# A change to a kernel

A Trainium2 kernel in raw Bass. Each change is traced through the code before it is run; then its result is given, and at the end why.

## The inputs

From the reference program:

~~~python
D_MODEL = 1024
BATCH = 1
SEQ = 512
DEPTH = 2
N_A_LAYERS = DEPTH // 2
N_B_LAYERS = DEPTH - N_A_LAYERS
D_FF = 2816
RMS_EPS = 1e-6
RWKV_HEAD_DIM = 64
RWKV_HEADS = D_MODEL // RWKV_HEAD_DIM
D_DECAY_LORA = 64
D_AAA_LORA = 64
D_MV_LORA = 32
D_GATE_LORA = 64
GN_EPS = 64e-5
DIL_GROUPS = ((128, 1), (512, 4), (2048, 16))
N_GROUPS = len(DIL_GROUPS)
ATTN_HEAD_DIM = 64
ATTN_HEADS = D_MODEL // ATTN_HEAD_DIM
Q_WIDTH = N_GROUPS * ATTN_HEADS * ATTN_HEAD_DIM
NEG_INF = -1e30
kernel_name = "rwkv7_yoco_dilated_macaron"
_drawn_inputs = setup_inputs
def setup_inputs(seed: int = 0) -> dict:
    key = jax.random.key(seed)
    ks = iter(jax.random.split(key, 40))
    f32 = jnp.float32
    D, F, NA, NB = D_MODEL, D_FF, N_A_LAYERS, N_B_LAYERS
    H, N = RWKV_HEADS, RWKV_HEAD_DIM
    def nrm(shape, scale):
        return jax.random.normal(next(ks), shape, f32) * scale
    def gain(shape):
        return 1.0 + nrm(shape, 0.02)
    def unif(shape, lo, hi):
        return jax.random.uniform(next(ks), shape, f32, lo, hi)
    return {
        "x": nrm((BATCH, SEQ, D), 1.0),
        "ffn_norm": gain((DEPTH, 2, D)),
        "ffn_w_in": nrm((DEPTH, 2, D, 2 * F), D ** -0.5),
        "ffn_w_out": nrm((DEPTH, 2, F, D), F ** -0.5),
        "mix_norm": gain((DEPTH, D)),
        "rwkv_mu": unif((NA, 6, D), 0.0, 1.0),
        "rwkv_w_rkv": nrm((NA, 3, D, D), D ** -0.5),
        "rwkv_w0": unif((NA, D), -5.0, -1.0),
        "rwkv_w1": nrm((NA, D, D_DECAY_LORA), D ** -0.5),
        "rwkv_w2": nrm((NA, D_DECAY_LORA, D), 0.1 * D_DECAY_LORA ** -0.5),
        "rwkv_a0": nrm((NA, D), 0.1),
        "rwkv_a1": nrm((NA, D, D_AAA_LORA), D ** -0.5),
        "rwkv_a2": nrm((NA, D_AAA_LORA, D), 0.5 * D_AAA_LORA ** -0.5),
        "rwkv_v0": 1.0 + nrm((NA - 1, D), 0.1),
        "rwkv_v1": nrm((NA - 1, D, D_MV_LORA), D ** -0.5),
        "rwkv_v2": nrm((NA - 1, D_MV_LORA, D), 0.5 * D_MV_LORA ** -0.5),
        "rwkv_g1": nrm((NA, D, D_GATE_LORA), D ** -0.5),
        "rwkv_g2": nrm((NA, D_GATE_LORA, D), D_GATE_LORA ** -0.5),
        "rwkv_k_k": 0.85 + nrm((NA, D), 0.05),
        "rwkv_k_a": 1.0 + nrm((NA, D), 0.05),
        "rwkv_r_k": nrm((NA, H, N), 0.1),
        "rwkv_ln_w": gain((NA, D)),
        "rwkv_ln_b": nrm((NA, D), 0.02),
        "rwkv_w_o": nrm((NA, D, D), D ** -0.5),
        "kv_norm": gain((D,)),
        "w_kv": nrm((D, 2 * Q_WIDTH), D ** -0.5),
        "k_norm": gain((N_GROUPS, ATTN_HEAD_DIM)),
        "attn_w_q": nrm((NB, D, Q_WIDTH), D ** -0.5),
        "q_norm": gain((NB, N_GROUPS, ATTN_HEAD_DIM)),
        "attn_w_o": nrm((NB, ATTN_HEADS * ATTN_HEAD_DIM, D), (ATTN_HEADS * ATTN_HEAD_DIM) ** -0.5),
    }
def setup_inputs(seed=0):
    import zlib
    import numpy as np
    out = dict(_drawn_inputs(seed))
    spreads = {}
    factors = {'ffn_norm': 3.323,
     'mix_norm': 2.884,
     'rwkv_w1': 8.0,
     'rwkv_w2': 8.0,
     'rwkv_k_k': 3.06,
     'rwkv_ln_w': 5.329,
     'rwkv_ln_b': 5.223,
     'kv_norm': 8.0,
     'k_norm': 8.0,
     'q_norm': 8.0}
    for name, (base, spread) in spreads.items():
        noise = np.random.default_rng([zlib.crc32(name.encode()), seed]).standard_normal(out[name].shape)
        drawn = base * np.exp(spread * noise) if base else spread * noise
        out[name] = __import__('jax').numpy.asarray(drawn.astype(out[name].dtype))
    for name, factor in factors.items():
        out[name] = (out[name] * factor).astype(out[name].dtype)
    return out
~~~

## The kernel

This version passes the check below. Parts that the changes do not touch are left out, as marked.

~~~python
from contextlib import ExitStack
import numpy as np
import concourse.bass as bass
from concourse import mybir
F32 = mybir.dt.float32
F32R = mybir.dt.float32r
ALU = mybir.AluOpType
ACT = mybir.ActivationFunctionType
AX = mybir.AxisListType
BF16 = mybir.dt.bfloat16
NEG = -1e30
P = 128
SLOTS = 4
LEAD = SLOTS - 1
# ... lines 15 to 17 left out
ORDER = """
    open+0.0 gs+0.5 yhi-2.0 amb+1.0 ub+1.1 join+0.5 xs+0.5 uk+1.0 yt-1.0 amb+1.1 flip+0.5 amk+1.0 uk+1.1 inv+0.5
    u+0.0 lift+1.0 odd+1.0 ysum-1.0 ycen-1.0 us+0.0 s+0.0 ktp+1.0 state+0.0 gs+1.0 decay+0.1 z+0.1 xs+1.0 zs+0.1
    ktok+1.0 amk+1.1 u+0.1 flip+1.0 s+0.1 us+0.1 inv+1.0 state+0.1 lift+1.1 z+0.2 ysq-1.0 zs+0.2 zwza+2.0 decay+0.2
    u+0.2 gs+1.1 join+1.1 yvar-1.0 us+0.2 xs+1.1 tw+2.0 s+0.2 flip+1.1 state+0.2 pscan+2.0 dec+2.0 decay+0.3 z+0.3
    kkp+2.0 zs+0.3 inv+1.1 pscan+2.1 u+0.3 ta+2.0 lift+1.2 s+0.3 kk+2.0 us+0.3 undec+2.0 gs+1.2 tk+2.0 state+0.3
    join+1.2 ara+2.0 decay+0.4 z+0.4 btp+1.0 xs+1.2 zs+0.4 kp+2.0 btok+1.0 u+0.4 kka+2.0 flip+1.2 us+0.4 s+0.4
    inv+1.2 root-1.0 state+0.4 zs+0.5 rk+2.0 lift+1.3 arr+2.0 decay+0.5 z+0.5 pend+2.0 u+0.5 gs+1.3 ynorm-1.0
    uscan+2.0 us+0.5 join+1.3 s+0.5 ytp-1.0 state+0.5 uscan+2.1 z+0.6 xs+1.3 bsp+2.0 flip+1.3 ys-1.0 bvp-1.0 inv+1.3
# ... lines 27 to 32 stand in the diff
        place, n = entry.split(".")
        at = max(place.find("+"), place.find("-"))
        order.append((place[:at], int(place[at:]), int(n)))
    steps = []
# ... lines 37 to 43 stand in the diff
    for k in range(2):
        steps.insert(steps.index(("zs", pairs - 1, 1)), ("wolo", pairs - 1, k))
    last = max(steps.index(("s", pairs - 1, chunks - 1)), steps.index(("gp", pairs - 2, 0)))
    steps[last + 1:last + 1] = [("wop", pairs - 1, k) for k in range(2)]
    steps[steps.index(("ylo", pairs - 1, 0))] = ("ylast", pairs - 1, 0)
    return steps
def build(nc, a, out, lo=0, upto=99):
    x_in = a["x"]
    _, T, D = x_in.shape
    KT = D // P
    FF = a["ffn_w_out"].shape[2]
    FT = FF // P
    TB = T // P
    EPS = 1e-6
    GROUPS = FT // 2
    G_CHUNKS = KT // 2
    FFN_CHUNKS = GROUPS * G_CHUNKS + FT
    assert T == 512 and D == 1024 and FT % 2 == 0 and GROUPS % 2 == 1 and (FT - 2) % SLOTS == 0
    ctx = ExitStack()
    with ctx:
# ... lines 64 to 67 left out
        GN_EPS = 64e-5
        psum = ctx.enter_context(nc.psum_tensor("bank", [P, 8, 512], F32))
        bank = [psum[:, i, :] for i in range(8)]
        def tensors(stack, **shapes):
# ... lines 72 to 77 stand in the diff
            head_ind=((KT, 2 * KT), F32))
        (w_raw,) = tensors(ctx, w_raw=((SLOTS, CHUNK), F32))
        with ExitStack() as c:
            units, bk, inv_x = tensors(
                c, units=((2, 2, NC, 2 * CH), F32), bk=((2, NC, 2, CH), F32), inv_x=((2, 256), F32))
        w_lo, square, ssq, rstd, diag = tensors(
            ctx, w_lo=((SLOTS, CHUNK), F32R), square=((2, T), F32), ssq=((T,), F32), rstd=((T,), F32),
            diag=((TB, P), F32))
        with ExitStack() as c:
            xg_hi, xg_lo, hid_hi, hid_lo, gate, up = tensors(
                c, xg_hi=((KT, T), F32R), xg_lo=((KT, T), F32R), hid_hi=((FT, T), F32R), hid_lo=((FT, T), F32R),
                gate=((2, T), F32), up=((2, T), F32))
        with ExitStack() as c:
# ... lines 91 to 110 stand in the diff
                c, k_all=((KT, T), F32), r_all=((KT, T), F32), v2=((KT, NC, CH), F32), lora_u=((2, T), F32),
                lora2=((2, D), F32))
        NG = a["k_norm"].shape[0]
        HEADS = D // HD
        with ExitStack() as c:
            with ExitStack() as c1:
                tensors(c1, xg_place=((2 * KT, T), F32))
            with ExitStack() as c2:
                values, probs, probs_t = tensors(
                    c2, values=((2, NG, TB, P), F32), probs=((2, 2, 2, 2 * P), F32), probs_t=((2, 2, 4, P), F32))
            with ExitStack() as c3:
                (spread_w,) = tensors(c3, spread_w=((2, 2, TB, 2, HD), F32))
            _, q_all = tensors(c, xg_again=((2 * KT, T), F32), q_all=((KT, NG, T), F32))
# ... lines 124 to 153 left out
        for i, (name, _) in enumerate(vectors):
# ... lines 155 to 158 left out
        PAR_QK = len(vectors) * KT
        PAR_EXT = PAR_QK + 2 * NG
        h_ready = sem("h_ready")
        lora_landed = sem("lora_landed")
        rwkv_const = sem("rwkv_const")
        lora_summed = sem("lora_summed")
        lora_gate_added = sem("lora_gate_added")
        sq_summed = sem("sq_summed")
        lora_ready = sem("lora_ready")
# ... lines 168 to 170 left out
        mix_lo_ready = sem("mix_lo_ready")
        projected = sem("projected")
        projection_copied = sem("projection_copied")
# ... lines 174 to 177 left out
        EVENTS = dict(
# ... lines 179 to 181 left out
            state=NC - 1, y=NC, yt=1, gn=6, ysq=1, root=1, bv=1, y_hi=1, y_lo=1)
        S = {name: sem(f"rwkv_{name}") for name in EVENTS}
        squared, norm_summed, norm_root, norm_inv = [sem(n) for n in ("squared", "norm_summed", "norm_root", "norm_inv")]
        v_even_copied, v_odd_copied, sel_ready, resets_ready = [sem(n) for n in (
# ... lines 186 to 195 left out
        w_lo_ready = sem("w_lo_ready")
        w_used = sem("w_used")
# ... lines 198 to 236 left out
        def load_chunk(sp, c, halves, i=None, step=0):
            s = c % SLOTS
            if i is not None or c >= SLOTS:
                sp.wait_ge(w_lo_ready, plus(c - SLOTS + 1, i, step))
# ... lines 241 to 248 left out
        def split_hi(act, c, i=None, step=0):
            s = c % SLOTS
            for h in range(2):
                act.wait_ge(w_landed[s][h], plus((c // SLOTS + 1) * 16, i, step * 16 // SLOTS))
            if i is not None or c >= SLOTS:
                act.wait_ge(w_used, plus(c - SLOTS + 1, i, step))
            act.activation(w_hi[:, s, :], w_raw[:, s, :], ACT.Copy).then_inc(w_hi_ready, 1)
        def split_lo(pool, c, i=None, step=0):
            s = c % SLOTS
            pool.wait_ge(w_hi_ready, plus(c + 1, i, step))
            pool.tensor_tensor(w_lo[:, s, :], w_raw[:, s, :], w_hi[:, s, :].bitcast(F32),
                               ALU.subtract).then_inc(w_lo_ready, 1)
# ... lines 261 to 268 left out
        def split_lo_run(pool, c, n):
            if n >= 2 * SLOTS:
                with pool.Fori(0, n // SLOTS) as i:
                    for u in range(SLOTS):
                        split_lo(pool, c + u, i, SLOTS)
                c, n = c + n // SLOTS * SLOTS, n % SLOTS
            for u in range(n):
                split_lo(pool, c + u)
        def products(pe, o, s, w0, x_hi, x_lo, start, stop):
            hi, lo = w_hi[:, s, w0:w0 + P], w_lo[:, s, w0:w0 + P]
            pe.matmul(o, hi, x_hi, start=start, stop=False)
            pe.matmul(o, hi, x_lo, start=False, stop=False)
            return pe.matmul(o, lo, x_hi, start=False, stop=stop)
        def products_turned(pe, o, s, w0, x_hi, x_lo, start, stop):
            hi, lo = w_hi[:, s, w0:w0 + 512], w_lo[:, s, w0:w0 + 512]
            pe.matmul(o, x_hi, hi, start=start, stop=False)
            pe.matmul(o, x_lo, hi, start=False, stop=False)
            return pe.matmul(o, x_hi, lo, start=False, stop=stop)
        def place(ph, m):
            return ph["order"].index(m)
        def update_dve(dve, ph):
            u, p, st = ph["update"], ph["prep"], ph["stat"]
            def new_x(i):
# ... lines 292 to 296 left out
                if i == KT - 1:
                    dve.wait_ge(w_used, ph["c0"])
                elif ph["order"] == IN_ORDER:
                    dve.wait_ge(out_done, ph["outs"] + i + 1)
                elif i == 3:
                    dve.wait_ge(w_used, ph["c0"] - G_CHUNKS)
# ... lines 303 to 339 left out
        def update_act(act, ph):
            u, p, st = ph["x"], ph["prep"], ph["stat"]
            for i, m in enumerate(ph["order"]):
                act.wait_ge(x_new, KT * u + i + 1)
                if ph["update"] is None:
                    act.wait_ge(w_used, ph["c0"] - QKV_CHUNKS + m // 2 + 1)
# ... lines 346 to 402 left out
        def ffn_load(sp, ph):
# ... lines 404 to 417 left out
            c1 = c0 + GROUPS * G_CHUNKS
# ... lines 419 to 423 left out
        def ffn_act(act, ph):
# ... lines 425 to 449 left out
            c1 = c0 + LEAD + GROUPS * G_CHUNKS
            split_hi_run(act, c1, min(FT, CHUNKS - c1))
        def ffn_dve(dve, ph):
            n, c0 = ph["n"], ph["c0"]
            base = ph["nth"] * FT
            def evacuate(t, half, i=None):
                dve.wait_ge(w_used, plus(c0 + G_CHUNKS * (t // 2 + 1), i, STEP))
# ... lines 457 to 484 left out
        def ffn_pe(pe, ph):
# ... lines 486 to 490 left out
            def group(c, g, half, i=None, first=False):
                for j in range(G_CHUNKS):
                    s = (c + j) % SLOTS
                    pe.wait_ge(w_lo_ready, plus(c + j + 1, i, STEP))
# ... lines 495 to 505 left out
                    last.then_inc(w_used, 1)
# ... lines 507 to 522 left out
            c1 = c0 + GROUPS * G_CHUNKS
            def rows(c, k, order, start=False, stop=False, i=None):
                s = c % SLOTS
                pe.wait_ge(w_lo_ready, plus(c + 1, i, SLOTS))
# ... lines 527 to 535 left out
                last.then_inc(w_used, 1)
# ... lines 537 to 543 left out
        def start_load(sp):
# ... lines 545 to 547 left out
            for i, v in enumerate((a["k_norm"], a["q_norm"][0])):
                row = PAR_QK - P + i * NG
                for half in range(2):
                    sp.dma_start(par_rows[row:row + NG, 1, half * HD:(half + 1) * HD], v).then_inc(par_landed, 16)
# ... lines 552 to 572 left out
        def start_act(act):
# ... lines 574 to 577 left out
            for c in range(LEAD):
# ... lines 579 to 582 left out
        CH = 64
        NC = T // CH
        UNITS = 2 * TB
        MIX_W, MIX_A, MIX_G, MIX_K, MIX_R, MIX_V = 1, 4, 5, 2, 0, 3
        MIXES = [MIX_K, MIX_R, MIX_V]
# ... lines 588 to 594 stand in the diff
        def one_minus_mu(j, k):
            return par_ext(j * KT + k)
        HALF = 7 * KT + NG
        def rest_of_half_ka(k):
# ... lines 599 to 606 left out
        def mix_act(act, n, c0):
            j, k, s = MIXES[n // KT], n % KT, n % RING
            act.wait_ge(h_ready, k + 1)
            if n >= RING:
                act.wait_ge(mix_lo_ready, n - RING + 1)
            act.activation(mixed[:, s], h[:, k, 0:T], ACT.Copy, scale=col(f"mu{j}", k)).then_inc(shift_scaled, 1)
        def mix_dve(dve, n):
            j, k, s = MIXES[n // KT], n % KT, n % RING
            dve.wait_ge(shift_scaled, n + 1)
            dve.scalar_tensor_tensor(mixed[:, s], h[:, k, 1:T + 1], one_minus_mu(j, k), mixed[:, s],
                                     ALU.mult, ALU.add).then_inc(mix_ready, 1)
        def mix_hi_act(act, n, c0):
            s = n % RING
            act.wait_ge(mix_ready, n + 1)
            if n >= RING:
                act.wait_ge(w_used, c0 + n - RING + 1)
            act.activation(mix_hi[:, s], mixed[:, s], ACT.Copy).then_inc(mix_hi_ready, 1)
        def mix_lo_dve(dve, n):
            s = n % RING
            dve.wait_ge(mix_hi_ready, n + 1)
            dve.tensor_tensor(mix_lo[:, s], mixed[:, s], mix_hi[:, s].bitcast(F32),
                              ALU.subtract).then_inc(mix_lo_ready, 1)
# ... lines 629 to 631 left out
        def scale_lora_dve(dve):
            dve.wait_ge(lora_landed, 16 * 3)
# ... lines 634 to 640 left out
        def before_rwkv_dve(dve, ph):
# ... lines 642 to 652 left out
            dve.wait_ge(w_used, ph["c0"] - FT)
# ... lines 654 to 657 left out
        def rwkv_load(sp, ph):
# ... lines 659 to 661 left out
            sp.wait_ge(w_used, c0 - FT)
            for (_, own), name in zip(lora_places(1), ("rwkv_w1", "rwkv_a1", "rwkv_g1")):
                sp.dma_start(own, a[name][0].rearrange("(k p) n -> p k n", p=P)).then_inc(lora_landed, 16)
            sp.wait_ge(x_new, KT * (ph["x"] + 1))
            sp.dma_start(lora2[0:HD, 0], a["rwkv_w2"][0]).then_inc(lora_landed, 16)
            sp.dma_start(lora2[HD:P, 0], a["rwkv_a2"][0]).then_inc(lora_landed, 16)
            sp.dma_start(lora2[HD:P, 1], a["rwkv_g2"][0]).then_inc(lora_landed, 16)
# ... lines 669 to 674 left out
        def norms_pe(pe):
            for k in range(KT):
                pe.wait_ge(squared, k + 1)
                last = pe.matmul(bank[0][0:2 * KT, :], head_ind[:, k, :], k_sq[:, k], start=k == 0, stop=k == KT - 1)
            last.then_inc(norm_summed, 1)
        def norms_act(act):
            act.wait_ge(norm_summed, 1)
            act.activation(inorms, bank[0][0:2 * KT, :], ACT.Sqrt).then_inc(norm_root, 1)
        def norms_dve(dve):
            dve.wait_ge(norm_root, 1)
            dve.tensor_scalar(inorms, inorms, 1e-12, None, ALU.max).then_inc(norm_inv, 1)
            dve.wait_ge(norm_inv, 1)
            dve.reciprocal(inorms, inorms).then_inc(norm_inv, 1)
        def rwkv_project_act(act, ph):
            c0 = ph["c0"]
            act.wait_ge(root_ready, ph["stat"] + 1)
            act.activation(stat[:, 3, 0:1], ones[:, 0:1], ACT.Sigmoid)
            for t in range(MIX_TILES):
                mix_act(act, t, c0)
# ... lines 694 to 703 stand in the diff
                    square_k_act(act, 2 * (t - KT - LEAD - 1))
                    square_k_act(act, 2 * (t - KT - LEAD - 1) + 1)
            copy_values_act(act, c0)
        def square_k_act(act, q):
            act.wait_ge(projection_copied, q + 1)
            act.activation(k_sq[:, q], k_all[:, q], ACT.Square, scale=col("rwkv_k_k", q)).then_inc(squared, 1)
# ... lines 710 to 717 left out
        def copy_values_act(act, c0):
            for m in range(8):
                if m < 7:
                    act.wait_ge(projected, 14 + m + 1)
                else:
                    act.wait_ge(w_used, c0 + 3 * KT)
                for dst, src in value_halves(m, 0):
                    act.activation(dst, src, ACT.Copy).then_inc(v_even_copied, 1)
        def copy_values_dve(dve, c0):
            for m in range(8):
                if m < 7:
                    dve.wait_ge(projected, 14 + m + 1)
                else:
                    dve.wait_ge(w_used, c0 + 3 * KT)
                for dst, src in value_halves(m, 1):
                    dve.tensor_copy(dst, src).then_inc(v_odd_copied, 1)
        def lora_act(act):
            act.wait_ge(lora_summed, 1)
            act.activation(lora_u[0:HD, 0], bank[0][0:HD, :], ACT.Tanh).then_inc(lora_ready, 1)
            act.activation(lora_u[HD:P, 0], bank[0][HD:P, :], ACT.Copy).then_inc(lora_ready, 1)
            act.wait_ge(lora_summed, 2)
            act.activation(lora_u[HD:P, 1], bank[1][0:HD, :], ACT.Copy).then_inc(lora_ready, 1)
            act.wait_ge(lora_gate_added, 1)
            act.activation(lora_u[HD:P, 1], lora_u[HD:P, 1], ACT.Sigmoid).then_inc(lora_ready, 1)
        def lora_gate_dve(dve):
            dve.wait_ge(lora_summed, 2)
            dve.wait_ge(lora_ready, 3)
            dve.tensor_tensor(lora_u[HD:P, 1, 1:T], bank[1][HD:P, 0:T - 1], lora_u[HD:P, 1, 1:T],
                              ALU.add).then_inc(lora_gate_added, 1)
        def copy_projection(act, i, c0):
            for m in range(8):
                if m < 7:
                    act.wait_ge(projected, 7 * i + m + 1)
                else:
                    act.wait_ge(w_used, c0 + KT * (i + 1))
                act.activation((k_all, r_all)[i][:, m], bank[m][:, :], ACT.Copy).then_inc(projection_copied, 1)
        def rwkv_project_dve(dve, ph):
            dve.wait_ge(rwkv_const, RWKV_CONSTS)
            dve.wait_ge(spread_done, ph["stat"] + 1)
            for k in range(KT):
                dve.scalar_tensor_tensor(h[:, k, 1:T + 1], x[:, k], col(ph["h_gain"], k), bank[5][:, :],
                                         ALU.mult, ALU.mult).then_inc(h_ready, 1)
                if k < RING:
                    mix_dve(dve, k)
# ... lines 762 to 771 stand in the diff
            sum_squares_pe(pe, ph)
            spread_pe(pe, ph)
            pe.wait_ge(rwkv_const, RWKV_CONSTS)
            for k in range(KT):
                pe.wait_ge(h_ready, k + 1)
                pe.matmul(bank[0][:, :], lora_wa[:, 0, k], h[:, k, 1:T + 1], start=k == 0, stop=False)
                last = pe.matmul(bank[0][:, :], lora_wa[:, 1, k], h[:, k, 0:T], start=False, stop=k == KT - 1)
                if k == KT - 1:
# ... lines 780 to 819 stand in the diff
        def work_bank(q, w):
            return bank[work_at[q, w] % 2]
        def work_free(pe, q, w):
# ... lines 823 to 830 left out
        def after_read(eng, q, w):
            if q >= 0:
                n = work_at[q, w]
                eng.wait_ge(work_read[n % 2], n // 2 + 1)
# ... lines 835 to 838 left out
        def done(ins, name):
            ins.then_inc(S[name], 1)
        def head(hh):
            return slice(hh * CH, (hh + 1) * CH)
        def chunks(t):
            return t.rearrange("p (c t) -> p c t", t=CH)
# ... lines 845 to 854 left out
        def y_bank(q):
            return bank[5 + 2 * (q % 2)]
        def values_copied(eng, m):
# ... lines 858 to 865 stand in the diff
                      start=True, stop=True).then_inc(work_done, 1)
            pe.matmul(work_bank(q, "za")[:, :], lora2[HD:P, 0, q * P:(q + 1) * P], lora_u[HD:P, 0],
                      start=True, stop=True).then_inc(work_done, 1)
        def tw_act(act, q, _):
            work_full(act, q, "zw")
            need(act, "exps", q - 1)
            read_work(act.activation(tw[:, :], work_bank(q, "zw")[:, :], ACT.Tanh, bias=half_w0(q), scale=0.5), q, "zw")
        def ta_act(act, q, _):
            work_full(act, q, "za")
            need(act, "bk", q - 1)
            read_work(act.activation(ta[:, :], work_bank(q, "za")[:, :], ACT.Tanh, bias=half_a0(q), scale=0.5), q, "za")
        def dec_act(act, q, _):
            after_read(act, q, "zw")
            need(act, "scan", q - 1, 2)
            done(act.activation(dec[:, :, 1:CH + 1], chunks(tw[:, :]), ACT.Exp, bias=minus_decay, scale=-0.5 * DECAY), "exps")
        def undec_act(act, q, _):
            after_read(act, q, "zw")
            need(act, "scan", q - 1)
            done(act.activation(undec[:, :, 1:CH + 1], chunks(tw[:, :]), ACT.Exp, bias=plus_decay, scale=0.5 * DECAY), "exps")
# ... lines 885 to 888 left out
        def pscan_dve(dve, q, n):
            if q == 0:
                dve.wait_ge(resets_ready, 4)
            need(dve, "pend", q - 1)
            need(dve, "exps", q, 1)
            half_scan(dve, pcum, dec, n)
        def uscan_dve(dve, q, n):
            need(dve, "bk", q - 1)
            need(dve, "exps", q, 2)
            half_scan(dve, ucum, undec, n)
        def pend_act(act, q, _):
            need(act, "scan", q, 2)
            need(act, "state", q - 3)
            done(act.activation(pend[:, q % 3, :], pcum[:, :, CH], ACT.Copy), "pend")
        def tk_act(act, q, _):
            after_read(act, q, "za")
            work_full(act, q - 1, "bs")
            done(act.activation(tk[:, :], ta[:, :], ACT.Identity, bias=rest_of_half_ka(q), scale=half_ka(q)), "tk")
        def kkp_pe(pe, q, _):
            if q == 0:
                pe.wait_ge(sel_ready, 2)
                pe.wait_ge(norm_inv, 2)
            work_free(pe, q, "kk")
            pe.matmul(work_bank(q, "kk")[:, :], sel[0:2 * KT, q, :], inorms,
                      start=True, stop=True).then_inc(work_done, 1)
        def kk_dve(dve, q, _):
            work_full(dve, q, "kk")
            need(dve, "kka", q - 1)
            need(dve, "ar", q - 1, 1)
            ins = dve.scalar_tensor_tensor(kk[:, :], k_all[:, q], col("rwkv_k_k", q), work_bank(q, "kk")[:, :],
                                           ALU.mult, ALU.mult)
            read_work(ins, q, "kk")
        def kka_dve(dve, q, _):
            after_read(dve, q, "kk")
            after_read(dve, q, "za")
            need(dve, "tk", q)
            done(dve.scalar_tensor_tensor(ta[:, :], ta[:, :], 1.0, kk[:, :], ALU.add, ALU.mult), "kka")
        def kp_pool(pool, q, _):
            need(pool, "tk", q)
            after_read(pool, q, "kk")
            done(pool.tensor_tensor(k_all[:, q], k_all[:, q], tk[:, :], ALU.mult), "kp")
        def ara_dve(dve, q, _):
# ... lines 931 to 942 stand in the diff
            work_full(pool, q - 2, "uk1", "ktok")
            done(pool.tensor_tensor(bk[:, q % 2, :, 0, :], chunks(ta[:, :]), ucum[:, :, 1:CH + 1], ALU.mult), "bk")
        def bkk_pool(pool, q, _):
            need(pool, "scan", q)
            need(pool, "kp", q)
            done(pool.tensor_tensor(bk[:, q % 2, :, 1, :], chunks(k_all[:, q]), ucum[:, :, 1:CH + 1], ALU.mult), "bk")
        def rk_pool(pool, q, _):
            need(pool, "kp", q)
            done(pool.tensor_tensor(tk[:, :], r_all[:, q], k_all[:, q], ALU.mult), "rk")
        def bsp_pe(pe, q, _):
            work_free(pe, q, "bs")
            need(pe, "rk", q)
            for c in range(NC):
                for hh in range(2):
                    last = pe.matmul(work_bank(q, "bs")[head(1 - hh), c:c + 1], tk[head(hh), c * CH:(c + 1) * CH],
                                     col("rwkv_r_k", q)[head(hh), :], start=True, stop=True)
            last.then_inc(work_done, 1)
        def bs_act(act, q, _):
            work_full(act, q, "bs")
            need(act, "bv", q - 4)
            read_work(act.activation(bs[:, q % 4, :], work_bank(q, "bs")[:, 0:NC], ACT.Copy), q, "bs")
        def unit_products(pe, q, w, n, which):
            work_free(pe, q, w)
# ... lines 966 to 972 stand in the diff
            need(pe, "bk", q, 1)
            unit_products(pe, q, f"ub{n}", n, 0)
        def uk_pe(pe, q, n):
            need(pe, "ar", q)
            need(pe, "bk", q)
# ... lines 978 to 1094 left out
        def rows_of(c, hh):
            return head(hh if c < NC // 2 else 1 - hh)
# ... lines 1097 to 1106 left out
        def key_values(pe, q, c):
            for hh in range(2):
                last = pe.matmul(bank[6][head(hh), c % 2 * CH:(c % 2 + 1) * CH], ktok[head(1 - hh), q % 2, c, :],
                                 v2[head(1 - hh), q, c, :], start=True, stop=False)
            done(last, "kv")
        def open_pe(pe, q, _):
            if q == 0:
                values_copied(pe, 7)
            need(pe, "us", q - 1)
            need(pe, "yt", q - 2)
            for n in range(2):
                after_read(pe, q, f"uk{n}")
            z_values(pe, q, 0)
            y_values(pe, q, 0)
        def z_pe(pe, q, c):
            need(pe, "state", q, c)
# ... lines 1123 to 1133 stand in the diff
            if c == 0:
                need(act, "zv", q, 1)
            else:
                need(act, "z", q, c)
            need(act, "u", q, c)
            done(act.activation(zs[:, :], bank[4][:, c % 2 * CH:(c % 2 + 1) * CH], ACT.Copy), "zs")
        def decay_act(act, q, c):
            need(act, "state", q, c)
            done(act.activation(decayed[:, :], state[:, c % 2, :], ACT.Copy, scale=pend[:, q % 3, c:c + 1]), "decayed")
# ... lines 1143 to 1189 left out
                done(dve.tensor_scalar(nxt, source, p_end, None, ALU.mult), "state")
            else:
                need(dve, "decayed", q, c)
                done(dve.scalar_tensor_tensor(nxt, source, p_end, decayed[:, :], ALU.mult, ALU.add), "state")
# ... lines 1194 to 1251 left out
            read_work(dve.tensor_tensor(ys[:, :], ys[:, :], work_bank(q, "bv")[:, :], ALU.add), q, "bv")
# ... lines 1253 to 1272 left out
        STEP_ACT = dict(tw=tw_act, ta=ta_act, dec=dec_act, undec=undec_act, pend=pend_act, tk=tk_act, decay=decay_act, bs=bs_act,
                        btok=btok_act, ktok=ktok_act, inv=inv_act, zs=zs_act, us=us_act, yt=yt_act, ysq=ysq_act,
                        root=root_act, ys=ys_act, yhi=yhi_act)
        STEP_DVE = dict(pscan=pscan_dve, uscan=uscan_dve, kk=kk_dve, kka=kka_dve, ara=ara_dve,
                        arr=arr_dve, amb=amb_dve, amk=amk_dve, gs=gs_dve, xs=xs_dve, state=state_dve,
                        ysum=ysum_dve, ycen=ycen_dve, yvar=yvar_dve, ynorm=ynorm_dve, ysb=ysb_dve, yg=yg_dve, ylast=ylast_dve)
        STEP_POOL = dict(kp=kp_pool, bkb=bkb_pool, bkk=bkk_pool, rk=rk_pool, odd=odd_pool, bv=bv_pool, ylo=ylo_pool)
        def pool_masks(pool):
# ... lines 1281 to 1302 left out
            for hh in range(2):
                m = head_ind[head(hh), :, :]
                ins = pool.affine_select(out=m, in_=m, compare_op=ALU.not_equal, fill=1.0, base=-hh,
                                         pattern=[[-2, KT], [1, 2 * KT]], channel_multiplier=0)
                if hh == 0:
                    chain(ins)
# ... lines 1309 to 1315 stand in the diff
            pool.affine_select(out=m, in_=m, compare_op=ALU.not_equal, fill=0.5, base=0,
                               pattern=[[-2, KT], [-1, 2], [0, HD]], channel_multiplier=1).then_inc(sel_ready, 1)
            pool.wait_ge(sel_ready, 2)
        def rwkv_act(act, ph):
            rwkv_project_act(act, ph)
            for kind, q, n in steps:
                if kind == "wohi":
                    split_hi(act, ph["c0"] + 3 * KT + n)
                elif kind in STEP_ACT:
                    STEP_ACT[kind](act, q, n)
            split_hi_run(act, ph["c0"] + 3 * KT + SLOTS, min(KT - 1, CHUNKS - ph["c0"] - 3 * KT - SLOTS))
        def rwkv_dve(dve, ph):
# ... lines 1328 to 1345 stand in the diff
                    split_lo(pool, ph["c0"] + 3 * KT + n)
                elif kind in STEP_POOL:
                    STEP_POOL[kind](pool, q, n)
            need(pool, "y", PAIRS_H - 1)
# ... lines 1350 to 1356 stand in the diff
            def wo_rows(k, ms, free=None):
                pe.wait_ge(w_lo_ready, c0 + k + 1)
                for m in ms:
                    last = products(pe, bank[m][:, :], (c0 + k) % SLOTS, m * P, y_hi[:, k], y_lo[:, k],
# ... lines 1361 to 1377 left out
            for k in range(SLOTS):
                wo_rows(k, late).then_inc(w_used, 1)
            for k in range(SLOTS, KT):
                if k == KT - 1:
                    need(pe, "y_lo", PAIRS_H - 1)
                wo_rows(k, range(KT)).then_inc(w_used, 1)
        COLS = 512
# ... lines 1385 to 1396 left out
        def qkv_source(kind, g, hf, j):
            w, first = (a["attn_w_q"][0], 0) if kind == "q" else (a["w_kv"], 0 if kind == "k" else NG * D)
            first += g * D + hf * COLS
            return [(w[(2 * j + kk) * P:(2 * j + kk + 1) * P, first:first + COLS],
                     lambda slot, kk=kk: slot[:, kk * COLS:(kk + 1) * COLS]) for kk in range(2)]
# ... lines 1402 to 1444 left out
        def qkv_pe(pe, ph):
            for gi, grp in enumerate(ph["groups"]):
                for j in range(QKV_CHUNKS):
                    c = ph["c0"] + gi * QKV_CHUNKS + j
                    pe.wait_ge(w_lo_ready, c + 1)
# ... lines 1450 to 1461 left out
                    last.then_inc(w_used, 1)
# ... lines 1463 to 1476 left out
        def qkv_act(act, ph):
            act.wait_ge(root_ready, ph["stat"] + 1)
            for gi, (kind, g, hf) in enumerate(ph["groups"]):
# ... lines 1480 to 1486 left out
                act.wait_ge(w_used, end)
# ... lines 1488 to 1524 left out
        def qkv_dve(dve, ph):
# ... lines 1526 to 1529 left out
            for gi, (kind, g, hf) in enumerate(ph["groups"]):
# ... lines 1531 to 1533 left out
                if kind == "v":
                    dve.wait_ge(w_used, end)
# ... lines 1536 to 1574 left out
        def qkv_pool(pool, ph):
# ... lines 1576 to 1582 left out
            for t in range(max(n, len(steps))):
                if t < n:
                    split_lo(pool, c + t)
                if t < len(steps):
                    if t < n:
                        pool.wait_ge(w_lo_ready, c + t + 1)
                    steps[t]().then_inc(attn_mask_step, 1)
                    pool.wait_ge(attn_mask_step, t + 1)
        UNITS_A = [(q, f, half) for q in range(PAIRS_H) for f in range(2) for half in range(2)]
        NU = len(UNITS_A)
        WO_ORDER = (4, 5, 6, 7, 0, 1, 2, 3)
        def attn_mask_steps(pool):
# ... lines 1595 to 1601 left out
            for b in range(TB):
                sel = select[:, b].rearrange("p (j r) -> p j r", r=TB)
# ... lines 1604 to 1632 left out
        def attn_load(sp, ph):
# ... lines 1634 to 1636 left out
            sp.wait_ge(w_used, ph["c0"] + len(Q_GROUPS) * QKV_CHUNKS)
# ... lines 1638 to 1646 left out
        def load_wo(sp, ph, j):
            k, first = j % SLOTS * 2, 0 if j >= SLOTS else COLS
            load_chunk(sp, ph["c0"] + len(Q_GROUPS) * QKV_CHUNKS + j, [
                (a["attn_w_o"][0, (k + kk) * P:(k + kk + 1) * P, first:first + COLS],
                 lambda slot, kk=kk: slot[:, kk * COLS:(kk + 1) * COLS]) for kk in range(2)])
        def score_bank(i, hh):
            return bank[2 * (i % 2) + hh]
        def scores_pe(pe, i):
            q, f, half = UNITS_A[i]
# ... lines 1656 to 1686 left out
        def pv_pe(pe, i):
            q, f, half = UNITS_A[i]
# ... lines 1689 to 1715 left out
        def attn_pe(pe, ph):
# ... lines 1717 to 1734 left out
            def wo_row(j, kk, k, m0):
                pe.wait_ge(w_lo_ready, c0 + j + 1)
# ... lines 1737 to 1741 left out
                if kk == 1:
                    last.then_inc(w_used, 1)
# ... lines 1744 to 1757 left out
        def exps_act(act, i):
            q, f, half = UNITS_A[i]
            for hh in range(2):
# ... lines 1761 to 1763 left out
                head = 2 * q + hh
                for e in range(2):
                    b = 2 * half + e
                    act.activation(probs[:, i % 2, hh, e], score_bank(i, hh)[:, e * 256:e * 256 + 256], ACT.Exp,
                                   bias=sums[:, f, b, 0, head:head + 1],
                                   accum_out=sums[:, f, b, 1, head:head + 1]).then_inc(p_ready, 1)
# ... lines 1770 to 1801 left out
        def negmax_dve(dve, i):
            q, f, half = UNITS_A[i]
# ... lines 1804 to 1808 left out
        def attn_dve(dve, ph):
            qkv_dve(dve, ph)
            for i in range(1, NU + 2):
# ... lines 1812 to 1819 left out
                if i >= 2:
                    q, f, half = UNITS_A[i - 2]
# ... lines 1822 to 1910 left out
        c, u, p, st, ssqs, outs, ffns, before = 0, 0, 0, 0, 0, 0, 0, None
        for ph in plan:
# ... lines 1913 to 1993 left out
~~~

## The check

Each version is built for the chip and then run in the instruction-level simulator with its race detector on. The run must end, and the outputs must be finite and agree with the reference within bounds. A version can fail by a data race, a semaphore race, a deadlock, NaN or inf, wrong values, a read of memory that it has not written, or a refusal by the build. The simulator fills memory that was never written with NaN and refuses most reads of bytes that still belong to an earlier tile. The race detector takes semaphore waits and drains, with what follows from them, as order. Queue order serves between TensorE's matmuls and transposes, except in the row-tile case below; on another engine it does not order a compute instruction's write after an earlier compute instruction's read, whatever the distance. It also counts as data races, when nothing orders them, two engines on one PSUM bank and 32-partition quadrant, reads included; two matmuls from different row tiles of one tiling mode into one bank and quadrant; and two Pool instructions in which different Q7 cores both read or both write the same 16 partitions, the cores being counted from each operand's start partition. A wait on an engine's compute instruction covers its earlier compute instructions. Most reads of SBUF or PSUM bytes last written under another tensor's name are refused, padding included.

## Change 1, to the kernel above

~~~diff
--- before.py
+++ after.py
@@ -27,6 +27,8 @@
     zs+0.6 lift+1.4 us+0.6 u+0.6 bs+2.0 s+0.6 bkb+2.0 gs+1.4 decay+0.6 ysb-1.0 state+0.6 join+1.4 bkk+2.0 z+0.7
     gp-1.0 xs+1.4 zs+0.7 u+0.7 flip+1.4 bv+0.0 us+0.7 yg-1.0 ylo-1.0 s+0.7 ub+2.0 inv+1.4 zs+1.0 lift+1.5
 """
+EARLY = ("zwza", "tw", "ta", "dec", "undec", "pscan", "uscan", "pend", "tk", "kkp", "kk", "kka", "kp", "ara", "arr",
+         "bkb", "bkk", "rk")
 def rwkv_steps(pairs, chunks):
     order = []
     for entry in ORDER.split():
@@ -37,7 +39,7 @@
     for i in range(-3, pairs + 3):
         for kind, ahead, n in order:
             q = i + ahead
-            if 0 <= q < pairs:
+            if 0 < q < pairs or q == 0 and kind not in EARLY:
                 steps.append((kind, q, n))
     for k in range(SLOTS):
         steps.insert(steps.index(("us", pairs - 1, k + 1)) + 1, ("wohi", pairs - 1, k))
@@ -72,6 +74,8 @@
             return [stack.enter_context(nc.sbuf_tensor(n, [P, *sh], dt)) for n, (sh, dt) in shapes.items()]
         CH, HD = 64, 64
         NC, UNITS = T // CH, 2 * TB
+        K_SQ_AT = 3 * KT * P + 32 + KT * (T + 1) + 12 * T
+        C2_GAP = K_SQ_AT - 2 * NC * 2 * CH - (5 * T + 4 * NC * (CH + 1) + 5 * CH + 40 + 4 * NC + 4 * NC * CH + 4 * 256 + 2 * P + NC * CH)
         x, w_hi, ident, ones, par, stat, umask, lmask, ident2, head_ind = tensors(
             ctx, x=((KT, T), F32), w_hi=((SLOTS, CHUNK), F32R), ident=((P,), F32), ones=((P,), F32),
             par=((256,), F32), stat=((4, 16), F32), umask=((2, P), F32), lmask=((LEVELS, CH), F32), ident2=((CH,), F32),
@@ -91,20 +95,19 @@
             x_rows, par_rows = tensors(c, x_rows=((TB, D), F32), par_rows=((2, P), F32))
         with ExitStack() as c:
             with ExitStack() as c1:
-                lora_wa, lora_g, h, mixed, mix_hi, mix_lo, k_sq = tensors(
-                    c1, lora_wa=((2, KT, P), F32), lora_g=((KT, P), F32), h=((KT, T + 1), F32), mixed=((4, T), F32),
+                lora_wa, lora_g, _, h, mixed, mix_hi, mix_lo, k_sq = tensors(
+                    c1, lora_wa=((2, KT, P), F32), lora_g=((KT, P), F32), c1_gap=((32,), F32), h=((KT, T + 1), F32), mixed=((4, T), F32),
                     mix_hi=((4, T), F32R), mix_lo=((4, T), F32R), k_sq=((KT, T), F32))
             with ExitStack() as c2:
-                (ar, sel, resets, dec, undec, pcum, ucum, tw, ta, kk, tk, yt, ysq, ys, pend, state, decayed, zs,
-                 us, cst, bs, _, btok, ktok, inv_u, inv_g, bv) = tensors(
-                    c2, ar=((3, NC, 2, CH), F32), sel=((KT, P), F32), resets=((NC, CH + 1), F32), dec=((NC, CH + 1), F32),
-                    undec=((NC, CH + 1), F32), pcum=((NC, CH + 1), F32), ucum=((NC, CH + 1), F32), tw=((T,), F32),
-                    ta=((T,), F32), kk=((T,), F32), tk=((T,), F32), yt=((T,), F32),
-                    ysq=((T,), F32), ys=((T,), F32), pend=((3, NC), F32), state=((2, CH), F32), decayed=((CH,), F32),
-                    zs=((CH,), F32), us=((CH,), F32), cst=((5, 8), F32), bs=((4, NC), F32), c2_gap=((64 + 2 * T,), F32),
-                    btok=((2, NC, CH), F32), ktok=((2, NC, CH), F32), inv_u=((2, 2, 256), F32), inv_g=((2, P), F32),
-                    bv=((NC, CH), F32))
-            tensors(c, both=((13320 + KT * T,), F32))
+                (tw, ta, dec, undec, resets, pcum, yt, ysq, ys, state, decayed, zs, us, cst, bs, btok, ktok, inv_u, inv_g, bv,
+                 _, ar, sel, ucum, kk, tk, pend) = tensors(
+                    c2, tw=((T,), F32), ta=((T,), F32), dec=((NC, CH + 1), F32), undec=((NC, CH + 1), F32),
+                    resets=((NC, CH + 1), F32), pcum=((NC, CH + 1), F32), yt=((T,), F32), ysq=((T,), F32), ys=((T,), F32),
+                    state=((2, CH), F32), decayed=((CH,), F32), zs=((CH,), F32), us=((CH,), F32), cst=((5, 8), F32),
+                    bs=((4, NC), F32), btok=((2, NC, CH), F32), ktok=((2, NC, CH), F32), inv_u=((2, 2, 256), F32),
+                    inv_g=((2, P), F32), bv=((NC, CH), F32), c2_gap=((C2_GAP,), F32), ar=((3, NC, 2, CH), F32),
+                    sel=((KT, P), F32), ucum=((NC, CH + 1), F32), kk=((T,), F32), tk=((T,), F32), pend=((3, NC), F32))
+            tensors(c, both=((13352 + KT * T,), F32))
             with ExitStack() as c3:
                 y_hi, y_lo = tensors(c3, y_hi=((KT, T), F32R), y_lo=((KT, T), F32R))
             k_all, r_all, v2, lora_u, lora2 = tensors(
@@ -588,7 +591,7 @@
         MIX_TILES = len(MIXES) * KT
         RING = 4
         RWKV_CONSTS = 6 + 6 + 1
-        FIRST_BANKS = ([2, 3, 4, 6, 7, 5, 0, 1], range(8), [1, 2, 3, 4, 5, 6, 7, 0])
+        FIRST_BANKS = (2, 3, 4, 6, 7, 5, 0, 1)
         DECAY = float(np.exp(-0.5))
         def par_ext(i, n=1):
             return par[:, PAR_EXT + i:PAR_EXT + i + n]
@@ -694,10 +697,18 @@
                 if t >= KT + LEAD and t % KT == LEAD:
                     copy_projection(act, t // KT - 1, c0)
                     if t > 2 * KT:
-                        norms_act(act)
+                        tw_act(act, 0, 0)
+                        ta_act(act, 0, 0)
                 mix_hi_act(act, t, c0)
                 if t >= LEAD:
                     split_hi(act, c0 + t)
+                if t == 2 * KT + LEAD:
+                    act.wait_ge(resets_ready, 4)
+                    dec_act(act, 0, 0)
+                    undec_act(act, 0, 0)
+                    norms_act(act)
+                    tk_act(act, 0, 0)
+                    pend_act(act, 0, 0)
                 if t == LEAD:
                     lora_act(act)
                 if KT + LEAD < t <= KT + LEAD + KT // 2:
@@ -762,10 +773,25 @@
             for k in range(RING):
                 mix_lo_dve(dve, k)
             lora_gate_dve(dve)
+            dve.memset(resets[:, :, :], 0.0).then_inc(resets_ready, 1)
+            dve.memset(dec[:, :, 0:1], 0.0).then_inc(resets_ready, 1)
+            dve.memset(undec[:, :, 0:1], 0.0).then_inc(resets_ready, 1)
+            dve.wait_ge(resets_ready, 1)
+            dve.memset(resets[:, :, 0:1], 1.0).then_inc(resets_ready, 1)
             for n in range(RING, MIX_TILES):
-                if n == MIX_TILES - 2:
+                mix_dve(dve, n)
+                if n == 2 * KT + RING:
+                    for half in range(2):
+                        pscan_dve(dve, 0, half)
+                    dve.wait_ge(norm_summed, 1)
+                    for half in range(2):
+                        uscan_dve(dve, 0, half)
                     norms_dve(dve)
-                mix_dve(dve, n)
+                    dve.wait_ge(projection_copied, 8 + 1)
+                    kk_dve(dve, 0, 0)
+                    kka_dve(dve, 0, 0)
+                    ara_dve(dve, 0, 0)
+                    arr_dve(dve, 0, 0)
                 mix_lo_dve(dve, n)
         def rwkv_project_pe(pe, ph):
             c0 = ph["c0"]
@@ -780,40 +806,51 @@
                     last.then_inc(lora_summed, 1)
                 last = pe.matmul(bank[1][:, :], lora_g[:, k], h[:, k, 1:T + 1], start=k == 0, stop=k == KT - 1)
             last.then_inc(lora_summed, 1)
-            for i in range(3):
+            def row(i, k, ms):
+                t = i * KT + k
+                s, slot = (c0 + t) % SLOTS, t % RING
+                pe.wait_ge(w_lo_ready, c0 + t + 1)
+                pe.wait_ge(mix_lo_ready, t + 1)
+                for m in ms:
+                    if k == 0 and i == 0:
+                        if m == 0:
+                            pe.wait_ge(lora_ready, 2)
+                        if m == 1:
+                            pe.wait_ge(lora_gate_added, 1)
+                    elif k == 0:
+                        pe.wait_ge(projection_copied, 8 * (i - 1) + m + 1)
+                    if i < 2:
+                        last = products(pe, bank[m][:, :], s, m * P, mix_hi[:, slot], mix_lo[:, slot], k == 0, k == KT - 1)
+                    else:
+                        last = products_turned(pe, bank[m][:, :], s, m % 2 * 512,
+                                               mix_hi[:, slot, m // 2 * P:m // 2 * P + P],
+                                               mix_lo[:, slot, m // 2 * P:m // 2 * P + P], k == 0, k == KT - 1)
+                    if k == KT - 1 and m < 7:
+                        last.then_inc(projected, 1)
+                return last
+            for i in range(2):
                 for k in range(KT):
-                    t = i * KT + k
-                    s, ms = (c0 + t) % SLOTS, t % RING
-                    pe.wait_ge(w_lo_ready, c0 + t + 1)
-                    pe.wait_ge(mix_lo_ready, t + 1)
-                    if k == 0 and i == 2:
-                        pe.wait_ge(projection_copied, 8 + 1)
-                        norms_pe(pe)
-                    for m in FIRST_BANKS[i] if k == 0 else range(8):
-                        if k == 0:
-                            if i == 2 and m == 0:
-                                pe.wait_ge(norm_root, 1)
-                            if i == 0:
-                                if m == 0:
-                                    pe.wait_ge(lora_ready, 2)
-                                if m == 1:
-                                    pe.wait_ge(lora_gate_added, 1)
-                            else:
-                                pe.wait_ge(projection_copied, 8 * (i - 1) + m + 1)
-                        if i < 2:
-                            last = products(pe, bank[m][:, :], s, m * P, mix_hi[:, ms], mix_lo[:, ms],
-                                            k == 0, k == KT - 1)
-                        else:
-                            last = products_turned(pe, bank[m][:, :], s, m % 2 * 512,
-                                                   mix_hi[:, ms, m // 2 * P:m // 2 * P + P],
-                                                   mix_lo[:, ms, m // 2 * P:m // 2 * P + P], k == 0, k == KT - 1)
-                        if k == KT - 1 and m < 7:
-                            last.then_inc(projected, 1)
-                    last.then_inc(w_used, 1)
+                    row(i, k, FIRST_BANKS if i == k == 0 else range(8)).then_inc(w_used, 1)
+            pe.wait_ge(lora_landed, 16 * 6)
+            pe.wait_ge(projection_copied, 8 + 2)
+            zwza_pe(pe, 0, 0)
+            row(2, 0, range(2, 8))
+            after_read(pe, 0, "zw")
+            norms_pe(pe)
+            after_read(pe, 0, "za")
+            row(2, 0, (1,))
+            row(2, 1, range(1, 8))
+            kkp_pe(pe, 0, 0)
+            row(2, 2, range(1, 8))
+            after_read(pe, 0, "kk")
+            for k in range(3):
+                row(2, k, (0,)).then_inc(w_used, 1)
+            for k in range(3, KT):
+                row(2, k, range(8)).then_inc(w_used, 1)
         steps = rwkv_steps(PAIRS_H, NC)
         WORK = dict(zwza=["zw", "za"], kkp=["kk"], bsp=["bs"], ub=["ub"], uk=["uk"], btp=["btok"], ktp=["ktok"],
                     ytp=["yt"], bvp=["bv"], gp=["gate"])
-        work_order = []
+        work_order = [(0, "zw"), (0, "za"), (0, "kk")]
         for kind, q, n in steps:
             work_order += [(q, f"{w}{n}" if kind in ("ub", "uk") else w) for w in WORK.get(kind, [])]
         work_at = {w: i for i, w in enumerate(work_order)}
@@ -858,8 +895,6 @@
             eng.wait_ge(v_even_copied, 2 * (m + 1))
             eng.wait_ge(v_odd_copied, 2 * (m + 1))
         def zwza_pe(pe, q, _):
-            if q == 0:
-                values_copied(pe, 1)
             work_free(pe, q, "zw")
             work_free(pe, q, "za")
             pe.matmul(work_bank(q, "zw")[:, :], lora2[0:HD, 0, q * P:(q + 1) * P], lora_u[0:HD, 0],
@@ -931,12 +966,12 @@
             need(dve, "scan", q, 2)
             after_read(dve, q, "kk")
             need(dve, "y", q - 3)
-            done(dve.scalar_tensor_tensor(ar[:, q % 3, :, 0, :], pcum[:, :, 0:CH], -2.0, chunks(kk[:, :]),
+            done(dve.scalar_tensor_tensor(ar[:, 2 - q % 3, :, 0, :], pcum[:, :, 0:CH], -2.0, chunks(kk[:, :]),
                                           ALU.mult, ALU.mult), "ar")
         def arr_dve(dve, q, _):
             need(dve, "scan", q, 2)
             need(dve, "y", q - 3)
-            done(dve.tensor_tensor(ar[:, q % 3, :, 1, :], pcum[:, :, 1:CH + 1], chunks(r_all[:, q]), ALU.mult), "ar")
+            done(dve.tensor_tensor(ar[:, 2 - q % 3, :, 1, :], pcum[:, :, 1:CH + 1], chunks(r_all[:, q]), ALU.mult), "ar")
         def bkb_pool(pool, q, _):
             need(pool, "scan", q)
             need(pool, "kka", q)
@@ -966,7 +1001,7 @@
             for c in range(4 * n, 4 * n + 4):
                 for hh in range(2):
                     last = pe.matmul(work_bank(q, w)[head(hh if which == 0 else 1 - hh), c % 4 * P:(c % 4 + 1) * P],
-                                     bk[head(hh), q % 2, c, which, :], ar[head(hh), q % 3, c, :, :], start=True, stop=True)
+                                     bk[head(hh), q % 2, c, which, :], ar[head(hh), 2 - q % 3, c, :, :], start=True, stop=True)
             last.then_inc(work_done, 1)
         def ub_pe(pe, q, n):
             need(pe, "ar", q)
@@ -1123,11 +1158,11 @@
             need(pe, "zv", q, c + 1)
             need(pe, "yv", q, c + 1)
             for hh in range(2):
-                last = pe.matmul(bank[4][rows_of(c, hh), c % 2 * CH:(c % 2 + 1) * CH], ar[head(hh), q % 3, c, 0, :],
+                last = pe.matmul(bank[4][rows_of(c, hh), c % 2 * CH:(c % 2 + 1) * CH], ar[head(hh), 2 - q % 3, c, 0, :],
                                  state[head(hh), c % 2, :], start=False, stop=True)
             done(last, "z")
             for hh in range(2):
-                last = pe.matmul(y_bank(q)[head(1 - hh), c * CH:(c + 1) * CH], ar[head(hh), q % 3, c, 1, :],
+                last = pe.matmul(y_bank(q)[head(1 - hh), c * CH:(c + 1) * CH], ar[head(hh), 2 - q % 3, c, 1, :],
                                  state[head(hh), c % 2, :], start=False, stop=False)
             done(last, "read_out")
         def zs_act(act, q, c):
@@ -1309,7 +1344,7 @@
             ins.then_inc(masks_ready, 1)
             pool.wait_ge(masks_ready, 1)
         def pool_select(pool, ph):
-            pool.wait_ge(w_used, ph["c0"] + 3 * KT)
+            pool.wait_ge(norm_summed, 1)
             pool.memset(sel[0:2 * KT, :, :], 0.0).then_inc(sel_ready, 1)
             pool.wait_ge(sel_ready, 1)
             m = sel[0:2 * KT, :, :].rearrange("p q (h d) -> p q h d", h=2)
@@ -1328,18 +1363,18 @@
             rwkv_project_dve(dve, ph)
             copy_values_dve(dve, ph["c0"])
             dve.wait_ge(w_used, ph["c0"] + 3 * KT)
-            dve.memset(resets[:, :, :], 0.0).then_inc(resets_ready, 1)
-            dve.memset(dec[:, :, 0:1], 0.0).then_inc(resets_ready, 1)
-            dve.memset(undec[:, :, 0:1], 0.0).then_inc(resets_ready, 1)
-            dve.wait_ge(resets_ready, 1)
-            dve.memset(resets[:, :, 0:1], 1.0).then_inc(resets_ready, 1)
             for kind, q, n in steps:
                 if kind in STEP_DVE:
                     STEP_DVE[kind](dve, q, n)
         def rwkv_pool(pool, ph):
             pool_masks(pool)
-            split_lo_run(pool, ph["c0"] + LEAD, 3 * KT - LEAD)
+            split_lo_run(pool, ph["c0"] + LEAD, 2 * KT)
             pool_select(pool, ph)
+            split_lo(pool, ph["c0"] + 2 * KT + LEAD)
+            pool.wait_ge(projection_copied, 8 + 1)
+            for step in (kp_pool, bkb_pool, bkk_pool, rk_pool):
+                step(pool, 0, 0)
+            split_lo_run(pool, ph["c0"] + 2 * KT + RING, KT - RING)
             for kind, q, n in steps:
                 if kind == "wolo":
                     need(pool, "y", q - 1)
@@ -1350,7 +1385,7 @@
             split_lo_run(pool, ph["c0"] + 3 * KT + 2, min(KT + LEAD - 2, CHUNKS - ph["c0"] - 3 * KT - 2))
         def rwkv_pe(pe, ph):
             rwkv_project_pe(pe, ph)
-            pe.wait_ge(lora_landed, 16 * 6)
+            values_copied(pe, 1)
             c0 = ph["c0"] + 3 * KT
             assert c0 % SLOTS == 2
             early, late = (2, 3, 4, 5, 6), (0, 1, 7)
~~~

### Trace

1. The diff, in order.
 - `EARLY` and `rwkv_steps`: eighteen kinds of pair 0 leave the step list.
 - `K_SQ_AT`, `C2_GAP`, the c1/c2 tensors: scratch is re-laid, with `c1_gap` of 32 floats and `both` 13352 + KT*T.
 - `FIRST_BANKS`: one tuple instead of three.
 - `rwkv_project_act`: at t = 19, `tw`, `ta`, then `dec`, `undec`, `norms`, `tk`, `pend` for pair 0.
 - `rwkv_project_dve`: the `resets`/`dec`/`undec` memsets move up, and a block at n = 20 holds `pscan`, `uscan`, `norms`, `kk`, `kka`, `ara`, `arr`.
 - `rwkv_project_pe`: `row`, with zwza, norms and kkp among the V rows on banks 0 and 1.
 - `work_order` starts with zw, za, kk of pair 0. `zwza_pe` loses `values_copied(pe, 1)`, which moves to `rwkv_pe`.
 - `ar` is indexed `2 - q % 3`.
 - `pool_select` waits for `norm_summed`; `rwkv_pool` runs kp, bkb, bkk, rk of pair 0 early.

2. Layout, in floats per partition. In c1, lora_wa 0..2048, lora_g ..3072, gap ..3104, h ..7208, mixed ..9256, mix_hi ..11304, mix_lo ..13352, k_sq ..17448. This gives `K_SQ_AT` = 3072 + 32 + 4104 + 6144 = 13352, as intended. In c2, tw 0, ta 512, dec 1024, undec 1544, resets 2064, pcum 2584..3104. The part before the gap sums to 2560+2080+320+40+32+2048+1024+256+512 = 8872, so `C2_GAP` = 13352-2048-8872 = 2432 and ar starts at 11304. Its slot 2 is 13352..14376, then sel ..15400, ucum ..15920, kk ..16432, tk ..16944, pend ..16968. Pair 0 uses ar slot 2, over k_sq, and does not touch mix_lo. The space total grows by 128 bytes; lines 124 to 153 are left out, so the total cannot be formed.

3. Do the early writes hit live lora weights? tw..pcum lie over lora_wa, lora_g and the gap, ending exactly where h starts. ACT passed `act.wait_ge(lora_summed, 2)` in `lora_act` at t = 3. DVE passed the same in `lora_gate_dve`, ahead of the memsets. The TensorE reads are complete by then.

4. Do writes over k_sq precede its read? `ucum` follows `dve.wait_ge(norm_summed, 1)`, `sel` follows the Pool wait on the same semaphore, and `tk` and `pend` follow `norms_act`. TensorE raises it from the last matmul reading k_sq, after `squared`. Ordered.

5. Banks. zw has n = 0 (bank 0), za n = 1 (bank 1), kk n = 2 (bank 0). Banks 0 and 1 were copied out under `projection_copied` 10. `norms_pe` writes bank 0 after `after_read(pe, 0, "zw")`. `kkp_pe` writes bank 0 after waiting `norm_inv` 2, which follows `norm_root`, the ACT read. V rows into bank 0 start after `after_read(pe, 0, "kk")`. `row` for k = 0 also waits on `projection_copied`, and the accumulations begin with start set on bank 1 and on bank 0 in turn.

6. ACT at t = 19, in order. `mix_act(19)` brings `shift_scaled` to 20, since each call adds 1 and the loop makes one call per t. `copy_projection(1)` needs rows up to 15, whose tiles ACT has issued. `tw_act` and `ta_act` wait for zwza on TensorE, which waits for copies 10 and `lora_landed` 96, both reached. `mix_hi_act(19)` waits for `mix_ready` 20, and DVE reaches n = 19 freely. `split_hi(c0+19)` waits for `w_used` c0+16, given by row 15. Then `resets_ready` 4, dec, undec. `norms_act` waits for `norm_summed`: TensorE needs row (2,0) on banks 2..7, with tile 16 and chunk 16 ready, then zw read. That is reached as well.

7. Next on ACT is `tk_act`. It needs za read, done by ACT itself; `work_full(act, -1, "bs")` concerns no pair. Then `pend_act(act, 0, 0)`: `need(act, "scan", q, 2)`. Who gives the first two scan counts? Only the two `pscan_dve(dve, 0, half)` calls, as the pair-0 `pscan` steps are now skipped in `steps`. Every other scan count comes later in DVE's stream, so the wait cannot be met otherwise.

8. Where does DVE stand? Its loop is `for n in range(RING, MIX_TILES): mix_dve(dve, n)` followed by `if n == 2 * KT + RING:`, with RING = 4 and KT = 8, so n = 20. Before the block it executes `mix_dve(20)`, whose first line is `dve.wait_ge(shift_scaled, 21)`. The 21st increment comes from `mix_act(act, 20, c0)`, the first line of ACT's iteration t = 20. ACT's block is guarded by `t == 2 * KT + LEAD`, which is 19 as LEAD = SLOTS - 1 = 3.

9. Could another increment lift `shift_scaled` to 21 first? In the printed code only `mix_act` increments it. The ACT loop is printed directly before the hunk, and there is one call per trip. Trips 0 to 19 give 20. Could ACT pass the wait on scan? Each engine runs its stream in order, and `mix_act(20)` sits behind `pend_act`. So ACT waits for scan 2, DVE waits for `shift_scaled` 21, and each one's signal stands behind the other's wait. This holds on every schedule.

10. The rest stalls too. TensorE stands in `kkp_pe` at `norm_inv` 2, which DVE's `norms_dve` would give after the scans. Pool in `kp_pool` needs "tk" and kk read, and kk never comes. None of them feeds ACT or DVE out of the circle.

11. Remaining places. Pool runs `split_lo_run` for 16 chunks up to c0+18, then the select, then chunk c0+19, before its pair-0 steps; the count then continues at c0+20 for 4, totalling c0+24. The `ar` index is changed alike in both DVE writers, `unit_products` and `z_pe`; readers in lines left out cannot be checked. `values_copied(pe, 1)` before the steps protects banks 0 and 1 for later work. No earlier data race shows up to the stall.

12. Weighing: the circle ACT `pend_act` to DVE `mix_dve(20)` to ACT `mix_act(20)` is certain and comes during the V projection, before any output. The space total and the unseen `ar` readers are only possible faults. The forecast is that the run hangs.

Verdict before the run: it deadlocks (chance of passing: 4 in 100).

### Result

The version deadlocked.

~~~text
DeadlockException: Deadlock detected!
simulate(): machine quiescent with 8 timeline(s) still parked — deadlock:
  Core 0: ACT waits for DVE, DVE waits for ACT.
  The program has branches, so an instruction said to be still to come may never run.
  Core 0: ACT is stuck at I-2489 (Activation, kernel.py:937): rwkv_scan (Sem119) is 0 and must be >= 2. DVE I-5637 (TensorScalarPtr, kernel.py:922) would add 1, but comes 2 instructions after I-5634, where DVE is stuck; 31 more instructions would add to it.
  Core 0: DVE is stuck at I-5634 (TensorScalarPtr, kernel.py:619): shift_scaled (Sem107) is 20 and must be >= 21. ACT I-2492 (Activation, kernel.py:615) would add 1, but comes 2 instructions after I-2489, where ACT is stuck; 3 more instructions would add to it.
  Core 0: PE is stuck at I-9241 (EventSemaphore, just before kernel.py:947): norm_inv (Sem158) is 0 and must be >= 2. DVE I-5647 (TensorScalarPtr, kernel.py:688) would add 1, but comes 8 instructions after I-5634, where DVE is stuck; 1 more instruction would add to it.
  Core 0: PL is stuck at I-1522 (TensorTensor, kernel.py:964): work_read0 (Sem116) is 1 and must be >= 2. ACT I-2557 (Activation, kernel.py:1050) would add 1, but comes 42 instructions after I-2489, where ACT is stuck; 50 more instructions would add to it.
  Core 0: SP is stuck at I-365 (DMACopy, kernel.py:245): w_lo_ready (Sem182) is 86 and must be >= 87. PL I-1532 (TensorTensor, kernel.py:262) would add 1, but comes 6 instructions after I-1522, where PL is stuck; 61 
~~~

## Trying a fix

Steps 7 to 9 found it: ACT at `pend_act` wants `rwkv_scan` 2 (0), DVE at `mix_dve(20)` wants `shift_scaled` 21 (20). PE's `norm_inv` and Pool's `work_read0` waits follow. Running DVE's block before `mix_dve(20)` supplies the scans without moving any ACT work.

~~~diff
--- before.py
+++ after.py
@@ -780,5 +780,4 @@
             dve.memset(resets[:, :, 0:1], 1.0).then_inc(resets_ready, 1)
             for n in range(RING, MIX_TILES):
-                mix_dve(dve, n)
                 if n == 2 * KT + RING:
                     for half in range(2):
@@ -793,4 +792,5 @@
                     ara_dve(dve, 0, 0)
                     arr_dve(dve, 0, 0)
+                mix_dve(dve, n)
                 mix_lo_dve(dve, n)
         def rwkv_project_pe(pe, ph):
~~~

After `mix_lo_dve(19)`, DVE needs only signals from ACT's trip 19 or from PE and Pool work that does not depend on ACT's trip 20. The scans release `pend_act`, and `norm_inv` releases `kkp_pe`. No count changes, and the build already settled the space total. The remaining risk is a hidden race in the new layout or an unseen `ar` reader, neither of which the first run reached. Chance of passing: 82 in 100.

The patched version passed the check.

The pass bears out the cause and that the patch cures the fault. Order and counts within ACT are untouched; the patched version was not run on a chip. Given up is only the place of `mix_dve(20)` on DVE: it now stands behind pair 0's block, from the scans to `arr_dve`. Moving `pend_act` behind `mix_act(20)` on ACT would also break the circle as the code reads, but was not run.

## Why change 1 failed

The rule that decides is that each of these engines executes its own stream in order, so a signal behind a wait that is never met never comes; the Trainium skill's page on PSUM calls the ScalarE and VectorE queues strict FIFO. Before the change, pair 0's `pscan` and `pend` stood in the step list, behind both projection loops.

The waits are real semaphore waits, and the Trainium skill's page "Debugging Trainium Hangs" lists unsatisfiable semaphore waits as a cause of hangs, so a chip would hang too.

The trace in hindsight. The forecast was right, and steps 7 to 9 decided it. In step 8 the wait is the second line of `mix_dve`, after the assignment of `j, k, s`, not the first; nothing turns on that.

Step 7 rested on left-out lines for `work_full(act, q - 1, "bs")` at pair -1 and for what `half_scan` increments. The first result settles both: ACT got past `tk_act` to `pend_act`, and a DVE instruction would add to `rwkv_scan`. Step 10's followers are confirmed as well.

The space total, left open in step 2, was settled when the failing version was built and run. The unseen `ar` readers of step 11 are settled by the pass of the patched version, which keeps the index.

To carry over. When work is moved early into two engines' unrolled loops under separate trip guards, write out both streams at the guarded trips. Check that the supplier's block does not sit behind a wait for a signal, here that of the next trip, that the consumer gives only after its own new wait.
